# A change to a kernel

A Trainium2 kernel in raw Bass. Each change is traced through the code before it is run; then its result is given, and at the end why.

## The inputs

From the reference program:

~~~python
D_MODEL = 1024
BATCH = 1
SEQ = 1024
DEPTH = 1
N_MIXERS = 3
PLE_DIM = 256
EPS = 1e-6
ATTN_HEADS = 16
ATTN_KV_HEADS = 4
ATTN_HEAD_DIM = 64
WINDOW = 128
ATTN_BLOCK = 128
CONV_WIDTH = 31
SSM_EXPAND = 2
SSM_D_INNER = SSM_EXPAND * D_MODEL
SSM_HEAD_DIM = 64
SSM_HEADS = SSM_D_INNER // SSM_HEAD_DIM
SSM_GROUPS = 8
SSM_STATE = 128
SSM_CONV = 4
SSM_CHUNK = 128
MLP_HIDDEN = 4 * D_MODEL
kernel_name = "hybrid_swa_conformer_ssd_trunk"
~~~

The reference program's inputs, by name, type and shape:

~~~text
x: float32 [1, 1024, 1024]
p: float32 [1, 1, 1024, 256]
mix_norm_g: float32 [1, 1024]
mlp_norm_g: float32 [1, 1024]
ple_norm_g: float32 [1, 1024]
a_wqkv: float32 [1, 1024, 1536]
a_q_norm_g: float32 [1, 64]
a_k_norm_g: float32 [1, 64]
a_sinks: float32 [1, 16]
a_wo: float32 [1, 1024, 1024]
b_w_pw1: float32 [0, 1024, 2048]
b_b_pw1: float32 [0, 2048]
b_w_dw: float32 [0, 31, 1024]
b_b_dw: float32 [0, 1024]
b_ln_g: float32 [0, 1024]
b_ln_b: float32 [0, 1024]
b_w_pw2: float32 [0, 1024, 1024]
b_b_pw2: float32 [0, 1024]
c_w_in: float32 [0, 1024, 6176]
c_w_conv: float32 [0, 4, 4096]
c_b_conv: float32 [0, 4096]
c_dt_bias: float32 [0, 32]
c_A_log: float32 [0, 32]
c_D: float32 [0, 32]
c_norm_g: float32 [0, 2048]
c_w_out: float32 [0, 2048, 1024]
m_w1: float32 [1, 1024, 4096]
m_w2: float32 [1, 4096, 1024]
ple_w_proj: float32 [1, 256, 1024]
ple_w_gate: float32 [1, 1024, 1024]
~~~

## The kernel

This version passes the check below. Parts that the changes do not touch are left out, as marked.

~~~python
from contextlib import ExitStack
import concourse.bass as bass
from concourse import mybir
F32 = mybir.dt.float32
F32R = mybir.dt.float32r
ALU = mybir.AluOpType
ACT = mybir.ActivationFunctionType
AX = mybir.AxisListType
P = 128
BANK = 512
EPS = 1e-6
HI, LO = 0, 1
# ... lines 13 to 19 stand in the diff
    H = sinks.shape[0]
    QKV = wqkv.shape[1]
    KV = (QKV // HD - H) // 2
    G = H // KV
    NB = T // P
    KT = D // P
    NG = w1.shape[1] // BANK
    MT = BANK // P
    PT = p.shape[1] // P
    NC = D // BANK
    GROUPS = KV
    assert (KT, NB, G, KV, HD, NG, PT, NC) == (8, 8, 4, 4, 64, 8, 2, 2)
# ... lines 32 to 39 left out
    def w1_unit(g, k):
        return 8 * g + (U_W1 + k)
    def rows_of(w, k, col, cols):
        return w[2 * k * P:(2 * k + 2) * P, bass.ds(col, cols)].rearrange("(k p) n -> p k n", p=P)
    with ExitStack() as ctx:
        def sem(name):
            return ctx.enter_context(nc.semaphore(name))
        def sb(name, shape, dt, where=ctx):
            return where.enter_context(nc.sbuf_tensor(name, shape, dt))
        WA = sb("WA", [P, 2 * 8192], F32R)
# ... lines 50 to 52 left out
        wo_raw = sb("wo_raw", [P, KT, D], F32)
        RES = sb("RES", [P, NB, D], F32)
        ring = sb("ring", [P, 2, D], F32)
        gain = sb("gain", [P, D], F32)
# ... lines 57 to 88 left out
        xb = sb("xb", [P, D], F32, in_a)
# ... lines 90 to 96 left out
        oT = sb("oT", [P, 2, 2, BANK], F32R, only_b)
# ... lines 98 to 105 left out
        wo_s = WA[:].rearrange("p (s k n) -> p s k n", s=2, k=KT)
# ... lines 107 to 112 left out
        ps = [ctx.enter_context(nc.psum_tensor(f"bank{i}", [P, BANK], F32)) for i in range(8)]
# ... lines 114 to 119 left out
        gain_in = sem("gain_in")
        x_in = sem("x_in")
# ... lines 122 to 132 left out
        scales_ready = sem("scales_ready")
# ... lines 134 to 136 left out
        wo_hi = sem("wo_hi")
        wo_even = sem("wo_even")
        wo_odd = sem("wo_odd")
# ... lines 140 to 142 left out
        xn_ready = sem("xn_ready")
        xT_done = sem("xT_done")
        xT_hi = sem("xT_hi")
        xT_ready = sem("xT_ready")
        projected = {X: sem(f"{X}_projected") for X in PARTS}
        squared = {X: sem(f"{X}_squared") for X in PARTS}
        summed = {X: sem(f"{X}_summed") for X in PARTS}
# ... lines 150 to 152 left out
        turned = {X: sem(f"{X}_turned") for X in PARTS}
        T_hi = {X: sem(f"{X}_T_hi") for X in PARTS}
        T_ready = {X: sem(f"{X}_T_ready") for X in PARTS}
# ... lines 156 to 161 left out
        biased = sem("biased")
# ... lines 163 to 173 left out
        oT_ready = sem("oT_ready")
        wo_half = sem("wo_half")
# ... lines 176 to 205 left out
        def wait(eng, s, value):
            if not isinstance(value, int) or value > 0:
                eng.wait_ge(s, value)
# ... lines 209 to 220 left out
        def turn_bank(X, hf):
            return ps[1] if X == "q0" and hf == 1 else ps[6]
        def b_banks(odd):
            return (ps[6], ps[7]) if odd else (ps[4], ps[5])
        def d_banks(odd):
# ... lines 226 to 242 stand in the diff
            for k in range(KT):
                sp.dma_start(wo_raw[:, k, :], wo[k * P:(k + 1) * P, :]).then_inc(wo_in[k], 16)
            def load_residual(b):
                sp.wait_ge(h_added, 2 * b)
                sp.dma_start(xr[:], x[bass.ds(b * P, P), :]).then_inc(xr_in, 16)
            for k in range(4):
                if k >= 2:
                    sp.wait_ge(w_split, U_W1 + k - 1)
                else:
                    sp.wait_ge(w_split, U_W1)
                sp.dma_start(ring[:, k % 2, :].rearrange("p (k n) -> p k n", k=2),
                             rows_of(w1, k, 0, BANK)).then_inc(ring_in[k % 2], 16)
                if k == 1:
                    sp.wait_ge(biased, H * NB)
                    sp.dma_start(xr[:], x[0:P, :]).then_inc(xr_in, 16)
# ... lines 258 to 260 left out
            sp.wait_ge(wo_half, 2 * NB)
            sp.wait_ge(h_added, 2 * NB)
            sp.dma_start(emb[:], p.rearrange("(b p) n -> p b n", p=P)).then_inc(emb_in, 16)
            sp.wait_ge(hn_ready, NB)
            sp.dma_start(gain[:], ple_g.partition_broadcast(P)).then_inc(gain_in, 16)
            def load_group(g, last):
                for k in range(MT):
                    sp.wait_ge(w_split, w2_unit(g, k) - 1)
                    sp.dma_start(ring[:, k % 2, :], w2[bass.ds(g * BANK + k * P, P), :]).then_inc(ring_in[k % 2], 16)
                for k in range(4):
                    sp.wait_ge(w_split, w1_unit(g, k) + 7)
                    src = rows_of(w_gate, k, 0, BANK) if last else rows_of(w1, k, g * BANK + BANK, BANK)
                    sp.dma_start(ring[:, k % 2, :].rearrange("p (k n) -> p k n", k=2), src).then_inc(ring_in[k % 2], 16)
# ... lines 274 to 276 left out
            for k in range(PT):
                sp.wait_ge(w_split, U_PROJ + k - 1)
                sp.dma_start(ring[:, k % 2, :], w_proj[k * P:(k + 1) * P, :]).then_inc(ring_in[k % 2], 16)
            for k in range(4):
                sp.wait_ge(w_split, U_GATE1 + k - 1)
                sp.dma_start(ring[:, k % 2, :].rearrange("p (k n) -> p k n", k=2),
                             rows_of(w_gate, k, BANK, BANK)).then_inc(ring_in[k % 2], 16)
            for s in range(NB * NC):
                c, b = s // NB, s % NB
                sp.wait_ge(out_ready, s + 1)
                sp.dma_start(out[b * P:(b + 1) * P, c * BANK:(c + 1) * BANK],
                             RES[:, b, c * BANK:(c + 1) * BANK]).then_inc(out_done, 16)
            sp.wait_ge(out_done, 16 * NB * NC)
        @block.gpsimd
        def _(pool):
# ... lines 292 to 302 left out
            def head_norm(X, b):
                stand(pool, summed[X], b + 1)
                pool.tensor_scalar(var[X][:], ssq[X][:], 1.0 / HD, EPS, ALU.mult, ALU.add).then_inc(var_ready[X], 1)
                pool.wait_ge(var_ready[X], b + 1)
                pool.tensor_tensor(rstd[X][:], var[X][:], half[:, 0:NH[X]], ALU.pow).then_inc(rstd_ready[X], 1)
# ... lines 308 to 317 left out
                               base=-1, pattern=[[1, 2 * P]], channel_multiplier=-1).then_inc(dist_step, 1)
            pool.wait_ge(dist_step, 3)
            def bias_of(h, cols, ready):
                slope = 2.0 ** (-8.0 * (h + 1) / H)
                pool.tensor_scalar(bias[:, h, cols], dist[:, cols], -slope, 1.0, ALU.mult, ALU.mult).then_inc(ready, 1)
# ... lines 323 to 331 stand in the diff
                stand(pool, scores_ready, 8 * b)
                copy(kT[:, :, :, 0, :].rearrange("p s v n -> p (s v) n"),
                     kT[:, :, :, 1, :].rearrange("p s v n -> p (s v) n")).then_inc(k_shifted, 1)
# ... lines 335 to 340 stand in the diff
                    stand(pool, exps_done, t - 1)
                pool.tensor_scalar(probs[:, i, :, 2 * P], sink[:, G * j:G * j + G], 1.0, 1.0, ALU.mult,
                                   ALU.mult).then_inc(sink_placed, 1)
            def body(n, x_too=True, last=False):
# ... lines 345 to 351 stand in the diff
                    row_norm(x_squared, x_var, x_rstd, n + 2)
                place_sinks(n, 3)
                if not last:
                    head_norm("k", n + 1)
                    shift_k(n + 1)
                    place_sinks(n + 1, 0)
# ... lines 358 to 360 left out
            head_norm("q8", 0)
            for j in range(GROUPS):
                if j == 3:
                    shift_k(1)
                pool.wait_ge(biased, G * (j + 1))
# ... lines 366 to 369 left out
                if j == 1:
                    head_norm("q0", 1)
                    row_norm(x_squared, x_var, x_rstd, 2)
                    place_sinks(0, 3)
                if j == 2:
                    head_norm("k", 1)
            place_sinks(1, 0)
            with pool.Fori(1, NB - 2) as n:
# ... lines 378 to 387 stand in the diff
        def _(act):
            def hi_unit(u, kind, k, free=()):
                for s, v in free:
                    wait(act, s, v)
                if isinstance(u, int) and u < U_W1:
                    act.wait_ge(raw_in[u % 8], 16 * (u // 8 + 1))
                    raw = RES[:, u % 8, :]
                else:
                    act.wait_ge(ring_in[k % 2], (u - (U_W1 + k % 2)) * 8 + 16)
                    raw = ring[:, k % 2, :]
                dst = split_to(kind, k, HI)
                nc.scalar.activation(dst, shaped(raw, dst), ACT.Copy).then_inc(w_hi, 1)
            def wo_hi_unit(k):
                act.wait_ge(projected["q8"], NB)
                act.wait_ge(wo_in[k], 16)
                nc.scalar.activation(wo_s[:, HI, k, :], wo_raw[:, k, :], ACT.Copy).then_inc(wo_hi, 1)
            def x_squares(b):
                act.wait_ge(x_in, 16 * (b + 1))
                wait(act, xT_done, 2 * b)
                nc.scalar.activation(xn[:], xb[:], ACT.Square, accum_out=row_ssq[:]).then_inc(x_squared, 1)
            def xT_hi_half(b, hf):
                act.wait_ge(xT_done, 2 * b + (1 + hf))
                wait(act, projected["q8"], b)
                nc.scalar.activation(xT[:, HI, 4 * hf:4 * hf + 4, :], tr_bank[hf][:].rearrange("p (k n) -> p k n", k=4),
# ... lines 412 to 422 stand in the diff
            def stage_v(b):
                act.wait_ge(projected["k"], b + 1)
                wait(act, v_ready, b)
                nc.scalar.activation(vnext[:], ps[0][:, KV * HD:2 * KV * HD], ACT.Copy).then_inc(v_staged, 1)
            def values(slot, s):
                return vz[:, slot, s, HD:(2 * KV + 1) * HD].rearrange("p (v a d) -> p v a d", v=KV, a=2)[:, :, 0, :]
            def v_hi_part(b):
                act.wait_ge(v_staged, b + 1)
                if isinstance(b, int) and b == 0:
                    act.wait_ge(zeros_ready, 2)
                wait(act, v_shifted, b)
                nc.scalar.activation(values(1, HI), vnext[:].rearrange("p (v d) -> p v d", v=KV),
                                     ACT.Copy).then_inc(v_hi, 1)
            def k_hi_part(b):
                act.wait_ge(turned["k"], b + 1)
                if isinstance(b, int) and b == 0:
                    act.wait_ge(zeros_ready, 2)
                wait(act, k_shifted, b)
                nc.scalar.activation(kT[:, HI, :, 1, :], ps[6][:].rearrange("p (a n) -> p a n", a=KV),
                                     ACT.Copy, scale=gk_col[:]).then_inc(T_hi["k"], 1)
            def q_hi_part(X, b, hf):
                j = (0 if X == "q0" else 2) + hf
                act.wait_ge(turned[X], 2 * b + (1 + hf))
                wait(act, scores_ready, 8 * b + (2 * j - 6))
# ... lines 447 to 456 left out
            def pT_hi_part(t):
                for kt in range(2):
                    act.wait_ge(probs_turned, 2 * t + (1 + kt))
                    wait(act, pv_done, t)
                    nc.scalar.activation(pT[:, HI, kt, :], pT_bank[kt][:], ACT.Copy).then_inc(pT_hi, 1)
# ... lines 462 to 469 left out
            def body(n, first=False, last=False, x_too=True):
                for j in range(GROUPS):
                    t = 4 * n + j
                    if j == 0:
                        part_squares("q8", n)
                        if not last:
                            xT_hi_half(n + 1, 0)
                            xT_hi_half(n + 1, 1)
                    if j == 3 and not last:
                        q_hi_part("q0", n + 1, 0)
# ... lines 480 to 485 stand in the diff
                    if j == 2 and not last:
                        part_squares("k", n + 1)
                        stage_v(n + 1)
                    if j == 3 and not last:
                        k_hi_part(n + 1)
                    if not (first and j < 2):
                        attention_out(*before(n, j, 2))
                    if not (first and j < 1):
                        pT_hi_part(t - 1)
                    if j == 1:
# ... lines 496 to 512 stand in the diff
                    act.wait_ge(attended, NB * GROUPS)
# ... lines 514 to 519 stand in the diff
            act.dma_start(sink[:], sinks.partition_broadcast(P)).then_inc(consts_in, 16)
            act.wait_ge(half_ready, 1)
# ... lines 522 to 550 stand in the diff
                stand(act, summed_sem, base + 2 * b + 2)
                src = RES[:].rearrange("p b n -> p (b n)")[:, bass.ds(b * D, D)]
                nc.scalar.activation(hn[:], src, ACT.Square, accum_out=row_ssq[:]).then_inc(h_squared, 1)
            def uT_hi_part(b, bb, banks):
                for hf in range(2):
                    act.wait_ge(pv_done, NB * GROUPS)
                    act.wait_ge(uT_done, 2 * bb + (hf + 1))
                    nc.scalar.activation(uT[:, HI, 4 * hf:4 * hf + 4, bass.ds(b * P, P)],
                                         banks[hf][:].rearrange("p (k n) -> p k n", k=4),
                                         ACT.Copy).then_inc(uT_hi, 1)
            def step(b, odd, last=False):
                if not last:
                    oT_hi_half(b + 1, 0)
# ... lines 564 to 574 stand in the diff
                step(2 * i + 4, False)
            for k in range(2, 4):
                hi_unit(w1_unit(0, k), "w1", k)
            step(NB - 1, True, last=True)
            def relu(g, i):
                act.wait_ge(z_ready, 8 * g + (i + 1))
                wait(act, hid_ready, 8 * g + (i - 1))
                nc.scalar.activation(act_buf[:, i % 2, :], ps[i % 4][:], ACT.Relu).then_inc(z_relu, 1)
            def hid_hi_part(g, i):
                act.wait_ge(z_squared, 8 * g + (i + 1))
                wait(act, w2_done, 16 * g)
                nc.scalar.activation(hid[:, HI, i % MT, (i // MT) * BANK:(i // MT + 1) * BANK],
                                     act_buf[:, i % 2, :], ACT.Copy).then_inc(hid_hi, 1)
            def group(g, first=False, last=False):
                for i in range(2 * MT):
                    if first and i == 0:
                        act.wait_ge(wo_half, 2 * NB)
# ... lines 592 to 613 left out
            def gate(s):
                act.wait_ge(gate_done, s + 1)
                wait(act, out_ready, s - 1)
                if s < 2:
                    act.wait_ge(hid_ready, 8 * NG)
                nc.scalar.activation(sig[:, s % 2, :], ps[4 + s % 2][:], ACT.Sigmoid).then_inc(sig_ready, 1)
# ... lines 620 to 634 left out
        def _(dve):
            def lo_unit(u, kind, k):
                raw = RES[:, u % 8, :] if isinstance(u, int) and u < U_W1 else ring[:, k % 2, :]
                dst, top = split_to(kind, k, LO), split_to(kind, k, HI)
                dve.wait_ge(w_hi, u + 1)
                nc.vector.tensor_tensor(dst, shaped(raw, dst), top.bitcast(F32), ALU.subtract).then_inc(w_split, 1)
            def x_norm(b):
                dve.wait_ge(x_rstd, b + 1)
                nc.vector.scalar_tensor_tensor(out=xn[:], in0=xb[:], scalar=row_rstd[:], in1=gain[:],
                                               op0=ALU.mult, op1=ALU.mult).then_inc(xn_ready, 1)
            def xT_lo_half(b, hf):
                dve.wait_ge(xT_hi, 2 * b + (1 + hf))
                nc.vector.tensor_tensor(xT[:, LO, 4 * hf:4 * hf + 4, :], tr_bank[hf][:].rearrange("p (k n) -> p k n", k=4),
                                        xT[:, HI, 4 * hf:4 * hf + 4, :].bitcast(F32),
                                        ALU.subtract).then_inc(xT_ready, 1)
            def head_sums(X, b):
                dve.wait_ge(squared[X], b + 1)
                cols = NH[X] * HD
                nc.vector.tensor_reduce(ssq[X][:], kn[:, 0:cols].rearrange("p (h d) -> p h d", d=HD), AX.X,
                                        ALU.add).then_inc(summed[X], 1)
            def head_scale(X, b):
                dve.wait_ge(rstd_ready[X], b + 1)
                if X == "k":
                    dve.wait_ge(v_staged, b + 1)
                if X == "q8":
                    dve.wait_ge(turned["q0"], 2 * b + 2)
                if X == "q0":
                    wait(dve, turned["q8"], 2 * b)
                cols = NH[X] * HD
                nc.vector.tensor_tensor(
                    heads[X][:].rearrange("p (h a d) -> p h a d", a=2, d=HD),
                    proj_bank[X][:, 0:cols].rearrange("p (h d) -> p h d", d=HD).unsqueeze(2)
                    .to_broadcast([P, NH[X], 2, HD]),
                    rstd[X][:].unsqueeze(2).unsqueeze(3).to_broadcast([P, NH[X], 2, HD]), ALU.mult
                ).then_inc(normed[X], 1)
            def k_lo_part(b):
                dve.wait_ge(T_hi["k"], b + 1)
                nc.vector.scalar_tensor_tensor(
                    out=kT[:, LO, :, 1, :], in0=ps[6][:].rearrange("p (a n) -> p a n", a=KV),
                    scalar=gk_col[:], in1=kT[:, HI, :, 1, :].bitcast(F32), op0=ALU.mult,
                    op1=ALU.subtract).then_inc(T_ready["k"], 1)
# ... lines 676 to 682 left out
            def v_lo_part(b):
# ... lines 684 to 686 left out
                nc.vector.tensor_tensor(values(LO), vnext[:].rearrange("p (v d) -> p v d", v=KV),
                                        values(HI).bitcast(F32), ALU.subtract).then_inc(v_ready, 1)
            def add_bias(n, j, first):
                t, i = 4 * n + j, j % 2
                for r in range(G):
                    if r == 0:
                        if first:
                            dve.wait_ge(bias_first, 1 + H)
                        else:
                            dve.wait_ge(bias_full, G * (j + 1))
                        wait(dve, probs_turned, 2 * t - 2)
                    if r % 2 == 0:
                        stand(dve, scores_ready, 2 * t + (1 + r // 2))
                    nc.vector.tensor_tensor_reduce(
                        probs[:, i, r, 0:2 * P], score_bank[r // 2][:, (r % 2) * 2 * P:(r % 2 + 1) * 2 * P],
                        bias[:, G * j + r, :], 1.0, 0.0, ALU.add, ALU.max, rmax[:, i, r:r + 1]).then_inc(biased, 1)
                dve.wait_ge(biased, 4 * t + 4)
# ... lines 704 to 716 left out
            def pT_lo_part(t):
                for kt in range(2):
                    dve.wait_ge(pT_hi, 2 * t + (1 + kt))
                    nc.vector.tensor_tensor(pT[:, LO, kt, :], pT_bank[kt][:], pT[:, HI, kt, :].bitcast(F32),
                                            ALU.subtract).then_inc(pT_ready, 1)
            def body(n, first=False, last=False, x_too=True):
                for j in range(GROUPS):
                    t = 4 * n + j
                    if j == 0:
                        head_sums("q8", n)
                    add_bias(n, j, first)
                    if j == 0:
                        if not last:
                            xT_lo_half(n + 1, 0)
                            xT_lo_half(n + 1, 1)
                        head_scale("q8", n)
                    if j == 1:
                        q_lo_part("q8", n, 0)
                    if j == 2:
# ... lines 736 to 741 stand in the diff
                            head_scale("k", n + 1)
                    if j == 3 and not last:
# ... lines 744 to 749 stand in the diff
                    if j == 3 and not last:
                        k_lo_part(n + 1)
                    if not (first and j < 1):
# ... lines 753 to 767 stand in the diff
                nc.vector.tensor_tensor(wo_s[:, LO, k, :], wo_raw[:, k, :], wo_s[:, HI, k, :].bitcast(F32),
                                        ALU.subtract).then_inc(wo_even, 1)
            def oT_lo_half(b, hf):
# ... lines 771 to 803 stand in the diff
                dve.wait_ge(xr_in, 16 * b + 16)
                dve.wait_ge(oT_ready, 2 * b + 2)
                for c in range(NC):
                    nc.vector.tensor_tensor(flat[:, bass.ds(b * D + c * BANK, BANK)], ps[2 * odd + c][:],
                                            xr[:, c * BANK:(c + 1) * BANK], ALU.add).then_inc(h_added, 1)
            def h_norm(b, bb, gains):
                dve.wait_ge(gain_in, 16 * gains)
                dve.wait_ge(h_rstd, bb + 1)
                nc.vector.scalar_tensor_tensor(out=hn[:], in0=flat[:, bass.ds(b * D, D)], scalar=row_rstd[:],
                                               in1=gain[:], op0=ALU.mult, op1=ALU.mult).then_inc(hn_ready, 1)
            def uT_lo_part(b, bb, banks):
                for hf in range(2):
                    dve.wait_ge(uT_hi, 2 * bb + (hf + 1))
                    nc.vector.tensor_tensor(uT[:, LO, 4 * hf:4 * hf + 4, bass.ds(b * P, P)],
                                            banks[hf][:].rearrange("p (k n) -> p k n", k=4),
                                            uT[:, HI, 4 * hf:4 * hf + 4, bass.ds(b * P, P)].bitcast(F32),
                                            ALU.subtract).then_inc(uT_ready, 1)
# ... lines 821 to 845 left out
            def hid_lo_part(g, i):
                cols = slice((i // MT) * BANK, (i // MT + 1) * BANK)
                dve.wait_ge(hid_hi, 8 * g + (i + 1))
                nc.vector.tensor_tensor(hid[:, LO, i % MT, cols], act_buf[:, i % 2, :],
                                        hid[:, HI, i % MT, cols].bitcast(F32), ALU.subtract).then_inc(hid_ready, 1)
# ... lines 851 to 891 left out
            for q in range(4):
                cols = slice((q % 2) * BANK, (q % 2 + 1) * BANK)
                dve.wait_ge(eT_hi, q + 1)
                nc.vector.tensor_tensor(eT[:, LO, q // 2, cols], ps[q][:], eT[:, HI, q // 2, cols].bitcast(F32),
                                        ALU.subtract).then_inc(eT_ready, 1)
# ... lines 897 to 905 left out
        def _(pe):
            def turn_x(b):
                pe.wait_ge(ident_ready, 1)
                pe.wait_ge(xn_ready, b + 1)
                wait(pe, T_ready["k"], b)
                wait(pe, T_ready["q0"], 2 * b)
                for hf in range(2):
                    for k in range(4):
                        kt = 4 * hf + k
                        mm = nc.tensor.transpose(tr_bank[hf][:, k * P:(k + 1) * P], xn[:, kt * P:(kt + 1) * P], ident[:])
                    mm.then_inc(xT_done, 1)
            def project(X, b, first_block=False, kts=range(KT)):
                pe.wait_ge(xT_ready, 2 * b + 2)
                if X == "k":
                    wait(pe, normed["q8"], b)
                if X == "q8":
                    pe.wait_ge(normed["k"], b + 1)
                w, at = {"k": (wq_kv, 0), "q0": (wq_q, 0), "q8": (wq_q, BANK)}[X]
                for kt in kts:
                    if first_block and kt % 2 == 0:
                        pe.wait_ge(w_split, 4 * PARTS.index(X) + kt // 2 + 1)
                    for i, (s, m) in enumerate(PASSES):
                        mm = nc.tensor.matmul(proj_bank[X][:], xT[:, s, kt, :], w[:, m, kt, at:at + BANK],
                                              start=(kt == 0 and i == 0), stop=(kt == KT - 1 and i == 2))
                if kts[-1] == KT - 1:
# ... lines 931 to 937 stand in the diff
            def turn_q(X, b, hf, after_x=True):
# ... lines 939 to 945 stand in the diff
                    if after_x:
                        pe.wait_ge(xT_ready, 2 * b + 3)
                if X == "q8" and hf == 1:
                    pe.wait_ge(T_ready["q8"], 2 * b + 1)
                for a in range(4):
                    mm = nc.tensor.transpose(turn_bank(X, hf)[:, a * P:(a + 1) * P],
                                             qn[:, (4 * hf + a) * P:(4 * hf + a + 1) * P], ident[:])
                mm.then_inc(turned[X], 1)
            def scores(n, j):
                t = 4 * n + j
                pe.wait_ge(T_ready["q0" if j < 2 else "q8"], 2 * n + (1 + j % 2))
                pe.wait_ge(T_ready["k"], n + 1)
                wait(pe, biased, 4 * t)
                for r in range(G):
                    dst = score_bank[r // 2][:, (r % 2) * 2 * P:(r % 2 + 1) * 2 * P]
                    for m in (HI, LO):
                        mm = nc.tensor.matmul(dst, qT[:, G * j + r, :], kT[:, m, j, :, :].rearrange("p a n -> p (a n)"),
                                              start=(m == HI), stop=(m == LO))
                    if r % 2 == 1:
                        mm.then_inc(scores_ready, 1)
            def turn_probs(n, j):
                t = 4 * n + j
                pe.wait_ge(probs_ready, t + 1)
                wait(pe, pT_ready, 2 * t)
                for kt in range(2):
                    for r in range(G):
                        mm = nc.tensor.transpose(pT_bank[kt][:, pos(r) * P:(pos(r) + 1) * P],
                                                 probs[:, j % 2, r, kt * P:(kt + 1) * P], ident[:])
                    mm.then_inc(probs_turned, 1)
            def weigh_values(n, j):
# ... lines 976 to 978 left out
                wait(pe, attended, t)
                done = 0
                for kt in range(2):
                    for s, m in PASSES:
                        for odd in range(2):
                            at = 2 * HD * j + (0 if odd else HD)
                            mm = nc.tensor.matmul(pv_bank[:, 0:2 * P], vz[:, kt, s, at:at + 2 * HD],
                                                  pT[:, m, kt, odd * 2 * P:(odd + 1) * 2 * P],
                                                  start=(done == 0), stop=(done == 11))
                            done += 1
                mm.then_inc(pv_done, 1)
            def before(n, j, lag):
# ... lines 991 to 997 stand in the diff
                        turn_x(n + 1)
                    if j == 1:
                        if not last:
                            project("q0", n + 1, kts=range(0, 5))
                        turn_q("q8", n, 0, after_x=not last)
                        if not last:
                            project("q0", n + 1, kts=range(5, KT))
                    if j == 2:
                        if not last:
                            project("k", n + 1, kts=range(0, 4))
                        turn_q("q8", n, 1)
                        if not last:
                            project("k", n + 1, kts=range(4, KT))
# ... lines 1011 to 1058 stand in the diff
                    pe.wait_ge(pT_ready, 2 * NB * GROUPS)
                    pe.wait_ge(attended, NB * GROUPS)
                wait(pe, uT_ready, 2 * bb - 2)
                for hf in range(2):
                    for k in range(4):
                        kt = 4 * hf + k
                        mm = nc.tensor.transpose(banks[hf][:, k * P:(k + 1) * P], hn[:, kt * P:(kt + 1) * P], ident[:])
                    mm.then_inc(uT_done, 1)
            def step(b, odd):
                project_out(b, odd)
                turn_h(b - 2, b - 2, b_banks(odd))
# ... lines 1070 to 1074 left out
            def group(g, first=False, last=False):
                for i in range(2 * MT):
                    th, m = i // MT, i % MT
                    if i == 0:
                        pe.wait_ge(w_split, w1_unit(g, 4))
# ... lines 1080 to 1084 left out
                    wait(pe, z_squared, 8 * g + (i - 3))
                    for kt in range(KT):
                        for q, (s, r) in enumerate(PASSES):
                            mm = nc.tensor.matmul(ps[i % 4][:], w1_s[:, s, kt, m * P:(m + 1) * P],
                                                  uT[:, r, kt, th * BANK:(th + 1) * BANK],
                                                  start=(kt == 0 and q == 0), stop=(kt == KT - 1 and q == 2))
                    mm.then_inc(z_ready, 1)
# ... lines 1092 to 1095 left out
                for b in range(NB):
# ... lines 1097 to 1101 left out
                    for c in range(NC):
                        a = 2 * b + c
                        wait(pe, h_summed, 16 * g + (a - 3))
                        for k in range(MT):
                            for q, (s, r) in enumerate(PASSES):
                                mm = nc.tensor.matmul(ps[4 + a % 4][:], hid[:, s, k, b * P:(b + 1) * P],
# ... lines 1108 to 1116 left out
            def gate(s):
# ... lines 1118 to 1127 left out
                for kt in range(KT):
                    for q, (u, m) in enumerate(PASSES):
                        mm = nc.tensor.matmul(ps[4 + s % 2][:], uT[:, u, kt, b * P:(b + 1) * P], w[:, m, kt, :],
                                              start=(kt == 0 and q == 0), stop=(kt == KT - 1 and q == 2))
                mm.then_inc(gate_done, 1)
            def embed(s):
# ... lines 1134 to 1138 left out
                for k in range(PT):
                    for q, (u, m) in enumerate(PASSES):
                        mm = nc.tensor.matmul(ps[6 + s % 2][:], eT[:, u, k, b * P:(b + 1) * P],
# ... lines 1142 to 1149 left out
            for q in range(4):
                for i in range(4):
                    b = (q % 2) * 4 + i
                    mm = nc.tensor.transpose(ps[q][:, i * P:(i + 1) * P], emb[:, b, (q // 2) * P:(q // 2 + 1) * P],
# ... lines 1154 to 1180 left out
~~~

## The check

Each version is built for the chip and then run in the instruction-level simulator with its race detector on. The run must end, and the outputs must be finite and agree with the reference within bounds. A version can fail by a data race, a semaphore race, a deadlock, NaN or inf, wrong values, a read of memory that it has not written, or a refusal by the build. The simulator fills memory that was never written with NaN and refuses most reads of bytes that still belong to an earlier tile.

## Change 1, to the kernel above

~~~diff
--- before.py
+++ after.py
@@ -13,7 +13,7 @@
 PASSES = ((HI, HI), (HI, LO), (LO, HI))
 MASKED = -1e30
 Q8_HEAD, Q8_TAIL = range(0, 6), range(6, 8)
-PARTS = ("q0", "k", "q8")
+PARTS = ("k", "q0", "q8")
 def trunk_layer(nc, x, p, mix_g, mlp_g, ple_g, wqkv, gq, gk, sinks, wo, w1, w2, w_proj, w_gate, out):
     T, D = x.shape
     HD = gq.shape[0]
@@ -226,17 +226,20 @@
             return (ps[2], ps[3]) if odd else (ps[0], ps[1])
         @block.sync
         def _(sp):
+            def load_x(b):
+                sp.wait_ge(xn_ready, b)
+                sp.dma_start(xb[:], x[bass.ds(b * P, P), :]).then_inc(x_in, 16)
             sp.dma_start(xb[:], x[0:P, :]).then_inc(x_in, 16)
-            sp.dma_start(gain[:], mix_g.partition_broadcast(P)).then_inc(gain_in, 16)
             for u in range(U_W1):
+                if u == 8:
+                    load_x(1)
                 if u >= 8:
                     sp.wait_ge(w_split, u - 8 + 1)
-                col = (0, 2 * BANK, BANK)[u // 4]
+                col = (2 * BANK, 0, BANK)[u // 4]
                 sp.dma_start(RES[:, u % 8, :].rearrange("p (k n) -> p k n", k=2),
                              rows_of(wqkv, u % 4, col, BANK)).then_inc(raw_in[u % 8], 16)
-            with sp.Fori(1, NB) as b:
-                sp.wait_ge(xn_ready, b)
-                sp.dma_start(xb[:], x[bass.ds(b * P, P), :]).then_inc(x_in, 16)
+            with sp.Fori(2, NB) as b:
+                load_x(b)
             sp.wait_ge(xn_ready, NB)
             sp.dma_start(gain[:], mlp_g.partition_broadcast(P)).then_inc(gain_in, 16)
             sp.wait_ge(projected["k"], NB)
@@ -323,9 +326,9 @@
             pool.memset(bias[:, :, 0:P], MASKED).then_inc(bias_first, 1)
             for h in range(H):
                 bias_of(h, slice(P, 2 * P), bias_first)
+            head_norm("k", 0)
             row_norm(x_squared, x_var, x_rstd, 1)
             head_norm("q0", 0)
-            head_norm("k", 0)
             def copy(to, what):
                 return pool.tensor_scalar(to, what.bitcast(F32), 1.0, 1.0, ALU.mult, ALU.mult)
             def shift_k(b):
@@ -335,6 +338,10 @@
             def shift_v(b):
                 stand(pool, pv_done, 4 * b)
                 copy(vz[:, 0], vz[:, 1]).then_inc(v_shifted, 1)
+            def wo_odd_unit(k):
+                pool.wait_ge(wo_hi, k + 1)
+                pool.tensor_tensor(wo_s[:, LO, k, :], wo_raw[:, k, :], wo_s[:, HI, k, :].bitcast(F32),
+                                   ALU.subtract).then_inc(wo_odd, 1)
             def place_sinks(n, j):
                 t, i = 4 * n + j, j % 2
                 if not isinstance(t, int) or t >= 2:
@@ -345,7 +352,11 @@
                 head_norm("q8", n)
                 place_sinks(n, 1)
                 place_sinks(n, 2)
+                if last:
+                    wo_odd_unit(1)
                 shift_v(n)
+                if last:
+                    wo_odd_unit(3)
                 if not last:
                     head_norm("q0", n + 1)
                 if x_too and not last:
@@ -378,10 +389,8 @@
                 body(n)
             body(NB - 2, x_too=False)
             body(NB - 1, last=True)
-            for k in range(1, KT, 2):
-                pool.wait_ge(wo_hi, k + 1)
-                pool.tensor_tensor(wo_s[:, LO, k, :], wo_raw[:, k, :], wo_s[:, HI, k, :].bitcast(F32),
-                                   ALU.subtract).then_inc(wo_odd, 1)
+            wo_odd_unit(5)
+            wo_odd_unit(7)
             with pool.Fori(0, 2 * NB) as b:
                 row_norm(h_squared, h_var, h_rstd, b)
         @block.scalar
@@ -412,11 +421,16 @@
                                      ACT.Copy).then_inc(xT_hi, 1)
             def part_squares(X, b):
                 act.wait_ge(projected[X], b + 1)
-                if X == "q0":
-                    wait(act, summed["q8"], b)
-                if X == "k":
+                if isinstance(b, int) and b == 0:
+                    if X == "q0":
+                        act.wait_ge(turned["k"], 1)
+                    if X == "q8":
+                        act.wait_ge(summed["q0"], 1)
+                elif X == "q0":
+                    act.wait_ge(summed["q8"], b)
+                elif X == "k":
                     act.wait_ge(summed["q0"], b + 1)
-                if X == "q8":
+                else:
                     act.wait_ge(turned["k"], b + 1)
                 cols = NH[X] * HD
                 nc.scalar.activation(kn[:, 0:cols], proj_bank[X][:, 0:cols], ACT.Square).then_inc(squared[X], 1)
@@ -480,6 +494,9 @@
                         q_hi_part("q0", n + 1, 1)
                     if j == 1 or j == 2:
                         q_hi_part("q8", n, j - 1)
+                    if last and j == 0:
+                        wo_hi_unit(0)
+                        wo_hi_unit(1)
                     exps(n, j)
                     if j == 1 and not last:
                         part_squares("q0", n + 1)
@@ -496,17 +513,16 @@
                         v_hi_part(n)
                     if j == 1 and x_too:
                         x_squares(n + 2)
-                    if last and j < 2:
-                        for k in range(4 * j, 4 * j + 4):
-                            wo_hi_unit(k)
-                    if last and j == 1:
+                    if last and j < 3:
+                        wo_hi_unit(2 * j + 2)
+                        wo_hi_unit(2 * j + 3)
+                    if isinstance(n, int) and n == NB - 2 and j == 1:
                         oT_hi_half(0, 0)
                         oT_hi_half(0, 1)
                     if last and j == 3:
                         oT_hi_half(1, 0)
-                        oT_hi_half(1, 1)
             def oT_hi_half(b, hf):
-                if isinstance(b, int) and b < 2:
+                if isinstance(b, int) and b < 3:
                     act.wait_ge(xT_done, 2 * NB)
                     act.wait_ge(attended, GROUPS * (b + 1))
                 else:
@@ -514,6 +530,7 @@
                 wait(act, wo_half, 2 * b + (hf - 1))
                 src = RES[:].rearrange("p b n -> p (b n)")[:, bass.ds(b * D + hf * BANK, BANK)]
                 nc.scalar.activation(oT[:, hf, HI, :], src, ACT.Copy).then_inc(oT_hi, 1)
+            act.dma_start(gain[:], mix_g.partition_broadcast(P)).then_inc(gain_in, 16)
             for col, g in ((gq_col, gq), (gk_col, gk)):
                 for a in range(2):
                     act.dma_start(col[a * HD:(a + 1) * HD, :], g.rearrange("(d a) -> d a", a=1)).then_inc(consts_in, 16)
@@ -522,29 +539,34 @@
             nc.scalar.activation(warm[:], half[:, 0:1], ACT.Exp)
             x_squares(0)
             for k in range(4):
-                hi_unit(k, "q0", k)
+                hi_unit(k, "kv", k)
             xT_hi_half(0, 0)
             xT_hi_half(0, 1)
             for k in range(4):
-                hi_unit(4 + k, "kv", k)
-            x_squares(1)
-            part_squares("q0", 0)
-            for k in range(4):
-                hi_unit(8 + k, "q8", k)
-            act.wait_ge(scales_ready, 1)
+                hi_unit(4 + k, "q0", k)
             part_squares("k", 0)
             stage_v(0)
+            hi_unit(8, "q8", 0)
+            hi_unit(9, "q8", 1)
+            x_squares(1)
+            act.wait_ge(scales_ready, 1)
+            k_hi_part(0)
+            hi_unit(10, "q8", 2)
+            hi_unit(11, "q8", 3)
+            part_squares("q0", 0)
             q_hi_part("q0", 0, 0)
             q_hi_part("q0", 0, 1)
-            k_hi_part(0)
             body(0, first=True)
             with act.Fori(1, NB - 2) as n:
                 body(n)
             body(NB - 2, x_too=False)
             body(NB - 1, last=True, x_too=False)
+            oT_hi_half(1, 1)
             attention_out(NB - 1, GROUPS - 2)
             pT_hi_part(NB * GROUPS - 1)
+            oT_hi_half(2, 0)
             attention_out(NB - 1, GROUPS - 1)
+            oT_hi_half(2, 1)
             def h_squares(b, summed_sem, base, bb):
                 act.wait_ge(attended, NB * GROUPS)
                 wait(act, uT_done, 2 * bb)
@@ -564,11 +586,9 @@
                     oT_hi_half(b + 1, 1)
                 uT_hi_part(b - 2, b - 2, b_banks(odd))
                 h_squares(b - 1, h_added, 0, b - 1)
-            oT_hi_half(2, 0)
-            oT_hi_half(2, 1)
             h_squares(0, h_added, 0, 0)
             for k in range(2):
-                hi_unit(w1_unit(0, k), "w1", k, [(wo_half, 1)])
+                hi_unit(w1_unit(0, k), "w1", k, [(wo_even, KT // 2), (wo_odd, KT // 2)])
             step(2, False)
             with act.Fori(0, (NB - 4) // 2) as i:
                 step(2 * i + 3, True)
@@ -736,6 +756,9 @@
                         q_lo_part("q8", n, 1)
                         if x_too:
                             x_norm(n + 2)
+                        if isinstance(n, int) and n == NB - 2:
+                            oT_lo_half(0, 0)
+                            oT_lo_half(0, 1)
                         if not last:
                             head_sums("k", n + 1)
                             head_scale("q0", n + 1)
@@ -744,6 +767,8 @@
                         q_lo_part("q0", n + 1, 0)
                         q_lo_part("q0", n + 1, 1)
                     invert(n, j)
+                    if last and j == 0:
+                        wo_even_unit(0)
                     if j == 1 and not last:
                         head_sums("q0", n + 1)
                     scale_probs(n, j)
@@ -753,15 +778,10 @@
                         pT_lo_part(t - 1)
                     if j == 1:
                         v_lo_part(n)
-                    if last and j < 2:
-                        for k in range(4 * j, 4 * j + 4, 2):
-                            wo_even_unit(k)
-                    if last and j == 1:
-                        oT_lo_half(0, 0)
-                        oT_lo_half(0, 1)
+                    if last and j < 3:
+                        wo_even_unit(2 * j + 2)
                     if last and j == 3:
                         oT_lo_half(1, 0)
-                        oT_lo_half(1, 1)
             flat = RES[:].rearrange("p b n -> p (b n)")
             def wo_even_unit(k):
                 dve.wait_ge(wo_hi, k + 1)
@@ -771,33 +791,37 @@
                 dve.wait_ge(oT_hi, 2 * b + (hf + 1))
                 nc.vector.tensor_tensor(oT[:, hf, LO, :], flat[:, bass.ds(b * D + hf * BANK, BANK)],
                                         oT[:, hf, HI, :].bitcast(F32), ALU.subtract).then_inc(oT_ready, 1)
+            dve.wait_ge(gain_in, 16)
+            x_norm(0)
+            lo_unit(0, "kv", 0)
+            lo_unit(1, "kv", 1)
+            xT_lo_half(0, 0)
+            xT_lo_half(0, 1)
+            lo_unit(2, "kv", 2)
+            lo_unit(3, "kv", 3)
             dve.wait_ge(consts_in, 16 * 5)
             nc.vector.tensor_scalar(nsink[:], sink[:], -1.0, None, ALU.mult)
             nc.vector.tensor_scalar(gq_s[:], gq_col[:], HD ** -0.5, None, ALU.mult).then_inc(scales_ready, 1)
-            dve.wait_ge(gain_in, 16)
-            x_norm(0)
             for k in range(4):
-                lo_unit(k, "q0", k)
-            xT_lo_half(0, 0)
-            xT_lo_half(0, 1)
-            for k in range(4):
-                lo_unit(4 + k, "kv", k)
+                lo_unit(4 + k, "q0", k)
+            head_sums("k", 0)
+            lo_unit(8, "q8", 0)
+            head_scale("k", 0)
+            lo_unit(9, "q8", 1)
             x_norm(1)
+            k_lo_part(0)
+            lo_unit(10, "q8", 2)
+            lo_unit(11, "q8", 3)
             head_sums("q0", 0)
-            for k in range(4):
-                lo_unit(8 + k, "q8", k)
-                if k == 1:
-                    head_scale("q0", 0)
-            head_sums("k", 0)
+            head_scale("q0", 0)
             q_lo_part("q0", 0, 0)
             q_lo_part("q0", 0, 1)
-            head_scale("k", 0)
-            k_lo_part(0)
             body(0, first=True)
             with dve.Fori(1, NB - 2) as n:
                 body(n)
             body(NB - 2, x_too=False)
             body(NB - 1, last=True, x_too=False)
+            oT_lo_half(1, 1)
             pT_lo_part(NB * GROUPS - 1)
             def add_attention(b, odd):
                 dve.wait_ge(wo_half, 2 * b + 2)
@@ -931,7 +955,10 @@
                     mm.then_inc(projected[X], 1)
             def turn_k(b):
                 pe.wait_ge(normed["k"], b + 1)
-                pe.wait_ge(T_ready["q0"], 2 * b + 1)
+                if isinstance(b, int) and b == 0:
+                    pe.wait_ge(xT_ready, 2)
+                else:
+                    pe.wait_ge(T_ready["q0"], 2 * b + 1)
                 for v in range(KV):
                     mm = nc.tensor.transpose(ps[6][:, v * P:(v + 1) * P], kn[:, v * P:(v + 1) * P], ident[:])
                 mm.then_inc(turned["k"], 1)
@@ -939,7 +966,7 @@
                 pe.wait_ge(normed[X], b + 1)
                 if X == "q0" and hf == 0:
                     if isinstance(b, int) and b == 0:
-                        pe.wait_ge(xT_ready, 2)
+                        pe.wait_ge(T_ready["k"], 1)
                     wait(pe, T_ready["q8"], 2 * b)
                 if X == "q8" and hf == 0:
                     pe.wait_ge(T_ready["k"], b + 1)
@@ -991,7 +1018,7 @@
                 return (n, j - lag) if j >= lag else (n - 1, j - lag + GROUPS)
             def body(n, first=False, last=False):
                 for j in range(GROUPS):
-                    if j == 0:
+                    if j == 0 and not last:
                         project("q8", n, first_block=first, kts=Q8_TAIL)
                     scores(n, j)
                     if j == 0 and not last:
@@ -1011,48 +1038,52 @@
                     if j == 3 and not last:
                         turn_q("q0", n + 1, 0)
                         turn_q("q0", n + 1, 1)
-                        project("q8", n + 1, kts=Q8_HEAD)
+                        project("q8", n + 1, kts=range(KT) if isinstance(n, int) and n == NB - 2 else Q8_HEAD)
                         turn_k(n + 1)
-                    if last and j == 2:
-                        project_out(0, False)
+                    if last and j >= 1:
+                        project_out(0, False, ks=range(2 * j - 2, 2 * j))
                     if not (first and j < 2):
                         weigh_values(*before(n, j, 2))
                     if not (first and j < 1):
                         turn_probs(*before(n, j, 1))
-            def project_out(b, odd):
-                if isinstance(b, int) and b < 2:
+            def project_out(b, odd, ks=range(KT)):
+                if isinstance(b, int) and b == 0:
                     pe.wait_ge(normed["q8"], NB)
                     pe.wait_ge(T_ready["q0"], 2 * NB)
-                    pe.wait_ge(wo_even, KT // 2)
-                    pe.wait_ge(wo_odd, KT // 2)
-                    if b == 1:
-                        pe.wait_ge(biased, H * NB)
+                if isinstance(b, int) and b == 1:
+                    pe.wait_ge(biased, H * NB)
                 wait(pe, h_added, 2 * b - 2)
-                for hf in range(2):
-                    pe.wait_ge(oT_ready, 2 * b + (hf + 1))
-                    for k in range(4):
-                        for c in range(NC):
-                            for i, (s, m) in enumerate(PASSES):
-                                mm = nc.tensor.matmul(ps[2 * odd + c][:], oT[:, hf, s, k * P:(k + 1) * P],
-                                                      wo_s[:, m, 4 * hf + k, c * BANK:(c + 1) * BANK],
-                                                      start=(hf == 0 and k == 0 and i == 0),
-                                                      stop=(hf == 1 and k == 3 and i == 2))
-                    mm.then_inc(wo_half, 1)
+                for k in ks:
+                    hf = k // 4
+                    if k == ks[0] or k == 4:
+                        pe.wait_ge(oT_ready, 2 * b + (hf + 1))
+                    if isinstance(b, int) and b == 0:
+                        pe.wait_ge((wo_even, wo_odd)[k % 2], k // 2 + 1)
+                    for c in range(NC):
+                        for i, (s, m) in enumerate(PASSES):
+                            mm = nc.tensor.matmul(ps[2 * odd + c][:], oT[:, hf, s, k % 4 * P:(k % 4 + 1) * P],
+                                                  wo_s[:, m, k, c * BANK:(c + 1) * BANK],
+                                                  start=(k == 0 and i == 0), stop=(k == KT - 1 and i == 2))
+                    if k % 4 == 3:
+                        mm.then_inc(wo_half, 1)
             turn_x(0)
-            project("q0", 0, first_block=True)
             project("k", 0, first_block=True)
+            project("q0", 0, first_block=True, kts=range(0, 6))
+            turn_k(0)
+            project("q0", 0, first_block=True, kts=range(6, KT))
+            project("q8", 0, first_block=True, kts=Q8_HEAD)
             turn_q("q0", 0, 0)
             turn_q("q0", 0, 1)
-            project("q8", 0, first_block=True, kts=Q8_HEAD)
-            turn_k(0)
             body(0, first=True)
             with pe.Fori(1, NB - 1) as n:
                 body(n)
             body(NB - 1, last=True)
-            project_out(1, True)
+            project_out(0, False, ks=range(6, KT))
             weigh_values(NB - 1, GROUPS - 2)
             turn_probs(NB - 1, GROUPS - 1)
+            project_out(1, True, ks=range(0, 4))
             weigh_values(NB - 1, GROUPS - 1)
+            project_out(1, True, ks=range(4, KT))
             def turn_h(b, bb, banks):
                 pe.wait_ge(hn_ready, bb + 1)
                 if isinstance(bb, int) and bb < 2:
~~~

### Trace

1. The diff, hunk by hunk.
- PARTS becomes ("k","q0","q8"); it indexes `w_split` thresholds in `project`.
- SP: the gain load leaves; `load_x(1)` moves to u == 8; weight columns go k, q0, q8; the x loop starts at 2.
- Pool: `head_norm("k", 0)` goes first; `wo_odd_unit` is spread over the last body.
- ACT: block-0 waits in `part_squares`; wo_hi units start at j == 0; oT halves of blocks 0, 1, 2 move earlier; gain DMA; new prologue; `hi_unit` w1 waits change.
- DVE: prologue reordered; `wo_even_unit` and oT_lo halves move.
- PE: `turn_k(0)`, `turn_q` waits, `project("q8", 7)` in full from body(6), `project_out` split by k, new tail.

2. Weight order. Units 0-3 come from column 2*BANK = 1024, the k and v columns. `hi_unit(k, "kv", k)` and `lo_unit(k, "kv", k)` use units 0-3, then q0 4-7, q8 8-11. `project` waits `4 * PARTS.index(X) + kt // 2 + 1`: k 1..4, q0 5..8, q8 9..12. DVE issues the lo units in exactly 0..11 order, ACT too. Consistent.

3. SP start. `load_x(1)` at u = 8 waits `xn_ready` >= 1, from `x_norm(0)`, which needs x_in, row_norm 0 and gain_in 16; gain now comes from ACT's queue. SP then waits `w_split` >= 1. DVE does `x_norm(0)` before lo_unit(0), needing only x_squares(0). No cycle. The later `gain` load on SP waits `xn_ready` NB, hence after the first gain load was used, and gain_in counts 16 then 32; ordered through DVE's `wait_ge(gain_in, 16)`.

4. x_squares(1) on ACT writes xn after `wait(act, xT_done, 2)`, and `row_ssq`. Pool's row_norm(1) stands after `head_norm("k", 0)`. DVE: head_sums k, lo 8, head_scale k (needs rstd k and v_staged 1), lo 9, x_norm(1). ACT: part_squares k, stage_v, hi 8, hi 9, x_squares(1). head_scale k needs stage_v, earlier on ACT. x_norm(1) needs x_squares(1) then Pool row_norm(1). Pool does head_norm k first, fed by DVE's head_sums. Progress holds. Does the SP x load race x_squares(0)? xn_ready 1 follows it through row_norm.

5. Prologue on PE: turn_x(0), project k, project q0 over kts 0-5 (w_split 5, 6, 7), turn_k(0), q0 6-7 (w_split 8), q8 0-5 (9, 10, 11), turn_q q0. DVE's lo 4-7 precede head_sums k. turn_k(0) needs normed k, after lo 8; hi 8 needs raw slot 0, reloaded after w_split 1. Then DVE lo 9 and x_norm(1) depend on nothing of PE beyond xT_done 2. k_lo_part(0) waits T_hi k from ACT's k_hi_part(0), which waits turned k = 1 and zeros_ready. It closes. project q8 waits normed k 1, met.

6. The shared buffer kn. `part_squares` writes kn; `heads["k"]` appears to be kn as well, since turn_k reads kn after normed["k"]. At block 0: k squares, head_sums, head_scale overwrites kn, turn_k reads, then q0 squares wait turned k >= 1. Then q8 waits summed q0 >= 1. k squares of block 1 wait `summed["q0"]` >= 2, q0 of block 1 waits summed q8 >= 1. All ordered; for b >= 1 in a register the `elif` runs, as before.

7. ps[6]: turn_k(0) writes it; k_hi_part and k_lo_part read it; `turn_q("q0", 0, 0)` writes ps[6] after `T_ready["k"]` >= 1. `turn_q("q0",0,1)` uses ps[1]; the q0 hf 1 target holds tr_bank data or similar; the old xT_ready 2 wait moved to turn_k(0), earlier on PE, and project waits it too. qn for q0 is written by head_scale q0, which waits `turned["q8"]` 0. head_scale reads the q0 bank, projected at 0. Fine.
Does PE's q8 head overlap a bank with k? proj_bank is left out; the wait on normed k 1 stays, as before. For k with q8: `wait(pe, normed["q8"], b)` is unchanged.

8. Steady bodies are unchanged except n = 6, which PE must treat: `pe.Fori(1, NB - 1)` runs n = 1..6 in a register, and there `isinstance(n, int)` is False. Does n = 6 then ever project q8 block 7 tails? body at n = 6 in the loop issues `kts=Q8_HEAD`, kts 0-5. In body(7, last=True), `if j == 0 and not last` skips Q8_TAIL. So `if kts[-1] == KT - 1` never fires for q8, block 7.

9. Is the loop in the printed PE main really still up to NB - 1? The diff shows as context `with pe.Fori(1, NB - 1) as n: body(n)` then `body(NB - 1, last=True)`; no line `body(NB - 2)` is added on PE. ACT and DVE do have `body(NB - 2, x_too=False)`, PE does not. Fori's bound is exclusive: ACT's `Fori(1, NB - 2)` is followed by body(NB - 2), so PE runs 1..6 in registers. Could Fori unroll with Python ints? The code's own distinctions, such as `if not isinstance(value, int) or value > 0` and `bass.ds(b * P, P)`, treat the index as a register value. With ints, the ACT and DVE special cases would not need separate calls.

10. Consequence: projected["q8"] gets one increment per completed projection, blocks 0..6, so it stops at 7. ACT body(7) at j == 0 issues `part_squares("q8", 7)`, which waits `projected["q8"]` >= 8. Nothing else raises it. ACT stalls there; DVE waits squared q8 >= 8 in head_sums; PE in body(7) issues scores(7, 0), weigh_values and so on, and its `turn_q("q8", 7, 0)` waits normed q8 >= 8. `wo_hi_unit` also waits `projected["q8"]` NB. All engines halt.

11. Is a read fault or race reached earlier? The oT halves of block 0 at n = 6, j == 1 run on ACT: waits xT_done 16, attended 4. DVE `oT_lo_half(0, ...)` at j == 2 of n = 6 waits oT_hi. xT_done 16 comes from turn_x(7) at j = 0 of PE body(6), so it is met. RES block 0 was raw weight slot 0 and now holds attention output; oT is written first here. The oT allocation in `only_b` shares space with left-out buffers, so an aliasing hazard there cannot be judged. ACT order at n = 6 does not block: turn_x(7) needs x_norm(7), made in body(5).

12. Remaining places, briefly. project_out(0) by k waits wo_even and wo_odd as k // 2 + 1, and Pool orders units 1, 3, 5, 7; the counts match, but these run after the stall. The w1 hi units wait both counters at 4, and ring writes are unaffected.

13. Weighing: prologue reorderings close on their semaphores. The skipped tail for block 7 is certain on every schedule if the loop index is a register, as the code indicates: `projected["q8"]` ends at 7 while ACT wants 8. The forecast is a hang, with a small reserve for a Fori whose index is an int or for an earlier aliasing fault in left-out lines.

Verdict before the run: it deadlocks (chance of passing: 7 in 100).

### Result

The version deadlocked.

~~~text
DeadlockException: Deadlock detected!
simulate(): machine quiescent with 32 timeline(s) still parked — deadlock:
  core 0 I-102: parked on SemWait { wait: SyncWait { sync_type: semaphore, id: 176, ant_name: Some("biased"), wait_mode: sem_ge_imm, wait_value: Some(128), wait_reg: None }, receive_overhead_ns: 0 }
  core 0 I-2136: parked on SemWait { wait: SyncWait { sync_type: semaphore, id: 148, ant_name: Some("q8_squared"), wait_mode: sem_ge_imm, wait_value: Some(8), wait_reg: None }, receive_overhead_ns: 7 }
  core 0 I-3721: parked on SemWait { wait: SyncWait { sync_type: semaphore, id: 176, ant_name: Some("biased"), wait_mode: sem_ge_imm, wait_value: Some(116), wait_reg: None }, receive_overhead_ns: 29 }
[cut]
~~~

## Trying a fix

Steps 8 to 10 found it: `projected["q8"]` stops at 7. The cut message shows the vector engine's `head_sums` parked on `q8_squared` 8, hence `scores(7, 1)` on `biased` 116 and the SP on `biased` 128. A repair must give PE block NB - 2 as an int.

~~~diff
--- before.py
+++ after.py
@@ -1076,6 +1076,7 @@
             turn_q("q0", 0, 1)
             body(0, first=True)
-            with pe.Fori(1, NB - 1) as n:
+            with pe.Fori(1, NB - 2) as n:
                 body(n)
+            body(NB - 2)
             body(NB - 1, last=True)
             project_out(0, False, ks=range(6, KT))
~~~

The int 6 selects `range(KT)`, so block 7's `q8` projection ends in body 6 and `projected["q8"]` reaches 8. The loop then covers 1 to 5, so no block is lost or repeated. New ground is the last body and tail: `project_out` split by k, with `wo_even`, `wo_odd`, `oT_ready` and `wo_half` closing when recounted. Aliasing of `oT` and the banks in left-out lines stays the main risk. Chance of passing: 86 in 100.

The patched version passed the check.

The run confirms that PE's literal block 6 restores the missing increment; the later hunks passed only together, and the patched version was not run on a chip. It cures the fault and gives up no part of the change. "A repair must give PE block NB - 2 as an int" is too strong: running `Q8_TAIL` again in the last body would also complete the count, but undo that part of the change.

## Why change 1 failed

A projection split over two bodies gives its increment only under `if kts[-1] == KT - 1`, so the full range or the tail has to run for every block. The change made the tail `if j == 0 and not last`; before it, plain `if j == 0` ran it in the last body too. The full range meant to replace it stands under `isinstance(n, int)`, which is false for the register index with which `pe.Fori(1, NB - 1)` runs block 6.

By the code no increment is left to come, so a chip would likely hang as well (not run): the Trainium skill's page on hangs names unsatisfiable semaphore waits as a cause.

The trace in hindsight. The forecast was right, and steps 8 to 10 decided it.

Step 10 is false in "its `turn_q("q8", 7, 0)` waits": PE never reaches that call, since it parks earlier, in `scores(7, 1)`. Step 5 is false in "depend on nothing of PE beyond xT_done 2": on ACT `hi_unit(9, ...)` and `x_squares(1)` follow `part_squares("k", 0)`, which waits for `projected["k"]` 1. Step 3 is false in "needing only x_squares(0)": `x_norm(0)` also waits for `gain_in` 16 and Pool's `x_rstd`.

Step 1 is false in "oT halves of blocks 0, 1, 2 move earlier" for block 1: its halves keep their place in the order of ACT and of DVE, since the call moved out of `body` was the last one in it. The second half of block 2 keeps its place on ACT too, between `attention_out(NB - 1, GROUPS - 1)` and `h_squares(0, h_added, 0, 0)`. The step's "in full from body(6)" is what the change set out to do, not what this version does, as step 8 finds. Its "spread over the last body" is loose too: Pool's units 5 and 7 stand after that body.

Step 7's "tr_bank data or similar" is a guess on left-out lines, and step 11 leaves the aliasing of `oT` open; the patched version's pass shows no fault from either in the simulator. Step 9's doubt over the loop index is settled by the deadlock.

To carry over. When a change selects work by `isinstance(n, int)` on one block, check on each engine that makes this selection that its body gets this block as a Python int and not as the register index of a `Fori`, and recount the increments against the last wait.
